# A change to a kernel

A Trainium2 kernel in Tile. Each change is traced through the code before it is run; then its result is given, and at the end why.

## The inputs

From the reference program:

~~~python
D_MODEL = 1024
BATCH = 1
SEQ = 512
DEPTH = 2
DEC_BATCH = 1
DEC_SEQ = 32
PAST_LEN = 1024
CHUNK = 64
N_A_LAYERS = DEPTH // 2
N_B_LAYERS = DEPTH - N_A_LAYERS
PLE_DIM = 256
D_FF = 2816
NORM_EPS = 1e-6
SSM_EXPAND = 2
D_INNER = SSM_EXPAND * D_MODEL
SSM_HEAD_DIM = 64
SSM_HEADS = D_INNER // SSM_HEAD_DIM
SSM_GROUPS = 4
SSM_HEADS_PER_GROUP = SSM_HEADS // SSM_GROUPS
D_STATE = 128
CONV_W = 4
CONV_DIM = D_INNER + 2 * SSM_GROUPS * D_STATE
IN_DIM = D_INNER + CONV_DIM + SSM_HEADS
SSD_CHUNK = CHUNK
SB_HEAD_DIM = 64
SB_HEADS = D_MODEL // SB_HEAD_DIM
SB_KV_HEADS = 4
SB_Q_PER_KV = SB_HEADS // SB_KV_HEADS
Q_BLOCK = 128
kernel_name = "yoco_mamba2_stickbreak_stream_step"
~~~

The reference program's inputs, by name, type and shape:

~~~text
x_prompt: float32 [1, 512, 1024]
x_sample: float32 [1, 32, 1024]
p_prompt: float32 [2, 1, 512, 256]
p_sample: float32 [2, 1, 32, 256]
state_ssm: float32 [1, 1, 32, 64, 128]
state_conv: float32 [1, 1, 3, 3072]
cache_k: float32 [1, 1024, 4, 64]
cache_v: float32 [1, 1024, 4, 64]
ffn_norm: float32 [2, 2, 1024]
ffn_w_gate: float32 [2, 2, 1024, 2816]
ffn_w_up: float32 [2, 2, 1024, 2816]
ffn_w_down: float32 [2, 2, 2816, 1024]
mix_norm: float32 [2, 1024]
ssm_w_in: float32 [1, 1024, 5152]
ssm_conv_w: float32 [1, 4, 3072]
ssm_conv_b: float32 [1, 3072]
ssm_dt_bias: float32 [1, 32]
ssm_a_log: float32 [1, 32]
ssm_d: float32 [1, 32]
ssm_norm: float32 [1, 2048]
ssm_w_out: float32 [1, 2048, 1024]
kv_norm: float32 [1024]
w_k: float32 [1024, 256]
w_v: float32 [1024, 256]
sb_w_q: float32 [1, 1024, 1024]
sb_w_o: float32 [1, 1024, 1024]
ple_norm: float32 [2, 1024]
ple_w_gate: float32 [2, 1024, 1024]
ple_w_proj: float32 [2, 256, 1024]
final_norm: float32 [1024]
~~~

## The kernel

This version passes the check below. Parts that the changes do not touch are left out, as marked.

~~~python
import concourse.bass as bass
import concourse.tile as tile
from concourse import mybir
F32 = mybir.dt.float32
F32R = mybir.dt.float32r
BF16 = mybir.dt.bfloat16
AF = mybir.ActivationFunctionType
ALU = mybir.AluOpType
P = 128
D = 1024
KC = D // P
TP = 512
TS = 32
T = TP + TS
H = T // 2
FF = 2816
NF = FF // P
GROUPS = ((0, 8), (8, 16), (16, 22))
NG = 4
NCH = 4
W = 547
SOFF = 515
PAST = 1024
EPS = 1e-6
BIG = -1.0e30
SP = 5
NORMS = {"f00": 0, "f01": 1, "f10": 2, "f11": 3, "m0": 4, "m1": 5, "kv": 6, "p0": 7, "p1": 8, "fin": 9}
def _body(tc, io):
    nc = tc.nc
    V, S, G, TE = nc.vector, nc.scalar, nc.gpsimd, nc.tensor
    from contextlib import ExitStack
    with ExitStack() as ctx:
        const = ctx.enter_context(tc.tile_pool(name="const", bufs=1))
        pool = ctx.enter_context(tc.tile_pool(name="pool", bufs=1))
        def halves(ap):
            return ap.rearrange("p (a b) -> p a b", a=2)
        xg = {}
        def open_xg():
            xg["st"] = ExitStack()
            xg["pool"] = xg["st"].enter_context(tc.tile_pool(name="xg", bufs=1, side="right", reuse_waits="tile"))
        open_xg()
        ctx.callback(lambda: xg["st"].close())
        gains = const.tile([P, 10, KC], F32, name="gains")
        nc.sync.dma_start(gains, io["gains"])
        x = [pool.tile([P, T], F32, tag=f"x{c}", name=f"x{c}") for c in range(KC)]
        vecs = const.tile([P, 24 * 4 + 24 + 16 + 16 + 2], F32, name="vecs")
# ... lines 47 to 53 left out
        hist = const.tile([P, 24, 3], F32, name="hist")
        nc.scalar.dma_start(hist, io["hist"])
        ones = const.tile([P, P], F32, name="ones")
        V.memset(ones, 1.0)
        epsb = const.tile([P, 1], F32, name="epsb")
        V.memset(epsb, EPS)
        ident = const.tile([P, P], F32, name="ident")
        G.affine_select(out=ident, in_=ones, compare_op=ALU.is_equal, fill=0.0, base=0, pattern=[[-1, P]], channel_multiplier=1)
        upper = const.tile([P, P], F32, name="upper")
        G.affine_select(out=upper, in_=ones, compare_op=ALU.is_ge, fill=0.0, base=0, pattern=[[1, P]], channel_multiplier=-1)
        identb = const.tile([P, P], BF16, name="identb")
        V.tensor_copy(identb, ident)
        def fetch_w(ap, n):
            raw = pool.tile([P, 1024], F32, tag="wraw", name="wraw", bufs=2)
            nc.sync.dma_start(raw[:, :n], ap)
            return raw
        def load_w(ap, n, eng=None, raw=None):
            if raw is None:
                raw = fetch_w(ap, n)
            hi = pool.tile([P, 1024], F32R, tag="whi", name="whi", bufs=2)
            S.activation(hi[:, :n], raw[:, :n], AF.Copy)
            lo = pool.tile([P, 1024], F32R, tag="wlo", name="wlo", bufs=2)
            (eng or V).tensor_tensor(out=lo[:, :n], in0=raw[:, :n], in1=hi[:, :n].bitcast(F32), op=ALU.subtract)
            return hi, lo
        def product(ps, wgt, xs, first=True, last=True, off=0):
            hi, lo = wgt
            n = len(xs)
            for k, (xh, xl) in enumerate(xs):
                wh = hi[:, off + k * P:off + (k + 1) * P]
                wl = lo[:, off + k * P:off + (k + 1) * P]
                steps = ((wh, xh), (wh, xl), (wl, xh))
                for j, (w, v) in enumerate(steps):
                    for a in range(2):
                        TE.matmul(ps[:, a, :H], w, v[:, a * H:(a + 1) * H],
                                  start=first and k == 0 and j == 0, stop=last and k == n - 1 and j == 2)
        def split(dst_hi, dst_lo, src):
            S.activation(dst_hi, src, AF.Copy)
            V.tensor_tensor(out=dst_lo, in0=src, in1=dst_hi.bitcast(F32), op=ALU.subtract)
# ... lines 92 to 96 left out
        class Norm:
            def __init__(self, name, ring=None, share=None):
                self.g = NORMS[name]
                self.name = name
                self.ring = ring
                self.share = share
                self.parts = [None] * KC
                self.acc = None
            def chunk(self, c):
                if self.ring is None:
                    h = xg["pool"].tile([P, T], F32R, tag=f"xh{c}", name=f"xh{c}")
                    l = xg["pool"].tile([P, T], F32R, tag=f"xl{c}", name=f"xl{c}")
                else:
                    h, l = self.ring()
                if self.share is None:
                    tag = "sq" if self.acc is not None else "acc"
                    sq = pool.tile([P, T], F32, tag=tag, name=tag, bufs=2 if tag == "sq" else 1)
# ... lines 114 to 121 left out
                self.parts[c] = (h, l)
            def scale(self, psum):
                if self.share is not None:
                    self.r = self.share.r
                else:
                    self.r = rsqrt_of(psum, [self.acc], D)
                return self.r
        def rsqrt_of(psum, accs, n, tag="r"):
# ... lines 130 to 133 left out
            y = pool.tile([P, T], F32, tag="sq", name="ry", bufs=2)
            S.activation(halves(y[:, :]), ps[:, :, :H], AF.Abs_reciprocal_sqrt, bias=epsb, scale=1.0 / n)
            m = pool.tile([P, T], F32, tag="sq", name="rm", bufs=2)
# ... lines 137 to 139 left out
            r = pool.tile([P, T], F32, tag=tag, name=tag)
            V.scalar_tensor_tensor(out=r, in0=m, scalar=1.5, in1=y, op0=ALU.add, op1=ALU.mult)
            return r
        def ffn(i, norm, after, psum, tmp, ring):
            r = None
            for lo_f, hi_f in GROUPS:
                hs = []
                for f in range(lo_f, hi_f):
# ... lines 148 to 156 left out
                    t = tmp.tile([P, T], F32, tag="ft", name="ft", bufs=2)
                    V.tensor_tensor(out=halves(t[:, :]), in0=pg[:, :, :H], in1=rv, op=ALU.mult)
                    S.activation(t, t, AF.Silu)
                    u = tmp.tile([P, T], F32, tag="fu", name="fu", bufs=2)
# ... lines 161 to 174 left out
        def ple_inputs(i, tmp):
            pr = tmp.tile([P, 2, T], F32, tag="plr", name="plr", bufs=1)
            nc.scalar.dma_start(pr, io["p"][i])
            ph = tmp.tile([P, 2, T], F32R, tag="plh", name="plh", bufs=1)
            pl = tmp.tile([P, 2, T], F32R, tag="pll", name="pll", bufs=1)
            split(ph, pl, pr)
            return [(ph[:, k, :], pl[:, k, :]) for k in range(2)]
        def ple(i, norm, after, psum, tmp):
            ps_in = ple_inputs(i, tmp)
            prj = tmp.tile([P, KC, T], F32, tag="plp", name="plp")
# ... lines 185 to 191 left out
            for m in range(KC):
# ... lines 193 to 197 left out
                t = tmp.tile([P, T], F32, tag="ft", name="ft", bufs=2)
# ... lines 199 to 203 left out
        def mamba(norm, after):
            with tc.tile_pool(name="mt", bufs=1, reuse_waits="tile") as tmp, \
                    tc.tile_pool(name="mp", bufs=2, space=bass.MemoryType.PSUM, reuse_waits="tile") as pm, \
                    tc.tile_pool(name="ma", bufs=4, space=bass.MemoryType.PSUM, reuse_waits="tile") as pa, \
                    tc.tile_pool(name="md", bufs=1, space=bass.MemoryType.DRAM) as pd:
                def psum():
                    return pm.tile([P, 2, 512], F32, tag="mm", name="mm")
                def aux():
                    return pa.tile([P, 512], F32, tag="aux", name="aux")
# ... lines 213 to 217 left out
                def hm(name, tag, bufs):
                    return tmp.tile([32, T], F32, tag=tag, name=name, bufs=bufs)
                acoef = const.tile([32, 1], F32, name="acoef")
# ... lines 221 to 254 left out
                acs_d = pd.tile([32, T], F32, name="acs_d")
                nc.scalar.dma_start(acs_d, acs)
                tok = tmp.tile([P, 5, 96], F32, tag="tok", name="tok")
# ... lines 258 to 262 left out
                cstate = tmp.tile([P, 24, 6], F32, tag="cstate", name="cstate")
                def conv_tile(j, unit, dst):
# ... lines 265 to 267 left out
                    u = tmp.tile([P, 550], F32, tag="cu", name="cu", bufs=2)
# ... lines 269 to 275 left out
                    cv = tmp.tile([P, W], F32, tag="cv", name="cv", bufs=2)
# ... lines 277 to 281 left out
                def in_proj(g):
                    o = {}
                    o["B"] = tmp.tile([P, W], F32, tag="B", name="B", bufs=2)
                    conv_tile(16 + g, 32 + g, o["B"])
                    o["C"] = tmp.tile([P, W], F32, tag="C", name="C", bufs=2)
                    conv_tile(20 + g, 36 + g, o["C"])
                    o["x"] = tmp.tile([P, 4, W], F32, tag="xs", name="xs", bufs=2)
                    for t in range(4):
                        conv_tile(4 * g + t, 16 + 4 * g + t, o["x"][:, t, :])
                    return o
                def in_proj_z(g):
                    z = tmp.tile([P, 4, T], F32, tag="z", name="z", bufs=1)
                    for t in range(4):
                        wgt = load_w(io["win"][4 * g + t], 1024)
                        ps = psum()
                        product(ps, wgt, norm.parts)
                        zt = tmp.tile([P, T], F32, tag="cv", name="zt", bufs=2)
                        V.tensor_tensor(out=halves(zt[:, :]), in0=ps[:, :, :H], in1=rv, op=ALU.mult)
                        S.activation(z[:, t, :], zt, AF.Silu)
                    return z
                def ssd(g, o):
                    y = tmp.tile([P, 4, T], F32, tag="y", name="y", bufs=1)
                    state = None
                    for c, (off, n) in enumerate(chunks):
# ... lines 306 to 308 left out
                        ab = tmp.tile([P, 8, n], F32, tag="ab", name="ab", bufs=2)
# ... lines 310 to 312 left out
                        cb = tmp.tile([P, P], F32, tag="cb", name="cb", bufs=1)
                        V.tensor_tensor(out=cb[:n, :n], in0=pc[:n, :n], in1=upper[:n, :n], op=ALU.mult)
                        ex = tmp.tile([P, 8, n], F32, tag="ex", name="ex", bufs=2)
# ... lines 316 to 322 left out
                        xd = tmp.tile([P, 8, 64], F32, tag="xd", name="xd", bufs=2)
                        V.tensor_tensor(out=xd[:n], in0=px[:n, :].rearrange("p (h d) -> p h d", d=64),
                                        in1=tok[:n, c, 32 + 8 * g:40 + 8 * g].unsqueeze(2).to_broadcast([n, 8, 64]), op=ALU.mult)
                        xw = tmp.tile([P, 8, 64], F32, tag="xw", name="xw", bufs=2)
# ... lines 327 to 330 left out
                        btok = tmp.tile([P, P], F32, tag="btok", name="btok", bufs=1)
                        V.tensor_copy(btok[:n, :], pb[:n, :P])
                        if sample:
                            state = tmp.tile([P, 8, 64], F32, tag="st", name="st", bufs=3)
                            nc.scalar.dma_start(state, io["ssm"][:, g * 512:(g + 1) * 512])
                        S.activation(ab, ab, AF.Exp)
                        fade = tmp.tile([P, 8, 1], F32, tag="fade", name="fade", bufs=2)
# ... lines 338 to 356 left out
                        new = tmp.tile([P, 8, 64], F32, tag="st", name="st", bufs=3)
# ... lines 358 to 369 left out
                def gnorm(g, y, z):
                    accs = []
                    for t in range(4):
                        (V if t % 2 else G).tensor_tensor(out=y[:, t, :], in0=y[:, t, :], in1=z[:, t, :], op=ALU.mult)
                        tag = "sq" if accs else "acc"
                        sq = pool.tile([P, T], F32, tag=tag, name=tag, bufs=2 if tag == "sq" else 1)
# ... lines 376 to 382 left out
                    for t in range(4):
                        V.scalar_tensor_tensor(out=y[:, t, :], in0=y[:, t, :], scalar=ssmg[:, 4 * g + t:4 * g + t + 1], in1=rg,
                                               op0=ALU.mult, op1=ALU.mult)
                        h = tmp.tile([P, T], F32R, tag="yh", name="yh", bufs=4)
                        l = tmp.tile([P, T], F32R, tag="yl", name="yl", bufs=4)
                        split(h, l, y[:, t, :])
                        parts.append((h, l))
                    return parts
                def out_proj(g, parts):
                    for m in range(KC):
                        if m % 2 == 0:
                            wgt = load_w(io["wout"][g, m // 2], 1024)
                        ps = psum()
                        product(ps, wgt, parts, off=(m % 2) * 512)
                        V.tensor_tensor(out=halves(x[m][:, :]), in0=ps[:, :, :H], in1=halves(x[m][:, :]), op=ALU.add)
                        if g == NG - 1:
                            after(m)
                cur = in_proj(0)
                waiting = None
                for g in range(NG):
                    y = ssd(g, cur)
                    if g + 1 < NG:
                        cur = in_proj(g + 1)
                    if waiting is not None:
                        out_proj(g - 1, waiting)
                    waiting = gnorm(g, y, in_proj_z(g))
                out_proj(NG - 1, waiting)
                nc.scalar.dma_start(io["conv"], cstate)
        def keys(norm, psum, tmp, kvp):
            kT, vT, vtok, kk, kl = [], [], [], [], []
            r = None
            for a in range(2):
                for which, lst in ((0, kT), (1, vT)):
# ... lines 416 to 420 left out
                    t = (tmp if which else kvp).tile([P, T], F32, tag=f"kv{which}{a}", name=f"kv{which}{a}")
# ... lines 422 to 424 left out
            for a in range(2):
                both = []
                low = kvp.tile([P, TP], F32R, name=f"kl{a}")
                for b in range(2):
                    own, other = slice(64 * b, 64 * b + 64), slice(64 - 64 * b, 128 - 64 * b)
                    t = kvp.tile([P, TP], F32R, name=f"kk{a}{b}")
                    S.activation(t[own, :], kT[a][own, :TP], AF.Copy)
                    V.tensor_tensor(out=low[own, :], in0=kT[a][own, :TP], in1=t[own, :].bitcast(F32), op=ALU.subtract)
                    S.activation(t[other, :], kT[a][own, :TP], AF.Copy)
                    both.append(t)
                kk.append(both)
                kl.append(low)
            for blk in range(5):
                n = P if blk < 4 else TS
                ps = psum()
                for a in range(2):
                    TE.transpose(ps[:n, 0, a * P:(a + 1) * P], vT[a][:, blk * P:blk * P + n], ident)
                t = kvp.tile([P, 256], F32, name=f"vt{blk}")
                V.tensor_copy(t[:n, :], ps[:n, 0, :256])
                vtok.append(t)
            return kT, kk, kl, vtok
        def attention(norm, after, kT, kk, kl, vtok):
            with ExitStack() as keep, \
                    tc.tile_pool(name="ap", bufs=1, space=bass.MemoryType.PSUM, reuse_waits="tile") as pp:
                qp = keep.enter_context(tc.tile_pool(name="aq", bufs=1, reuse_waits="tile"))
                def psum(tag="mm"):
                    return pp.tile([P, 2, 512], F32, tag=tag, name=tag, bufs=2 if tag == "z" else 1)
                qT = [qp.tile([P, 4, T], F32, name=f"qT{a}") for a in range(2)]
                def queries(a):
                    for c in range(4 * a, 4 * a + 4):
                        wgt = load_w(io["wq"][c], 1024)
                        ps = psum("z" if c in (1, 2) else "mm")
                        product(ps, wgt, norm.parts)
                        if c == 0:
                            norm.scale(lambda: psum("z"))
                        V.scalar_tensor_tensor(out=halves(qT[a][:, c % 4, :]), in0=ps[:, :, :H], scalar=0.125,
                                               in1=halves(norm.r[:, :]), op0=ALU.mult, op1=ALU.mult)
                def mix(a, tmp, tags):
                    parts = []
                    for e in range(4):
                        h = tmp.tile([P, T], F32R, name=f"oh{a}{e}")
                        l = tmp.tile([P, T], F32R, name=f"ol{a}{e}")
                        for i in range(2):
                            cols = slice(i * H, (i + 1) * H)
                            split(h[:, cols], l[:, cols], qT[a][:, e, cols])
                        parts.append((h, l))
                    for m in range(KC):
                        wgt = load_w(io["wo"][m, :, 512 * a:512 * a + 512], 512)
                        ps = psum(tags[m % len(tags)])
                        product(ps, wgt, parts)
                        V.tensor_tensor(out=halves(x[m][:, :]), in0=ps[:, :, :H], in1=halves(x[m][:, :]), op=ALU.add)
                        if a == 1:
                            after(m)
                with tc.tile_pool(name="at", bufs=1, reuse_waits="tile") as tmp:
                    ntri = tmp.tile([P, P], F32R, name="ntri")
                    nones = tmp.tile([P, P], F32R, name="nones")
                    tri = tmp.tile([P, P], F32, name="tri")
# ... lines 482 to 484 left out
                    mask = tmp.tile([P, 4, P], BF16, name="mask")
                    G.memset(mask, 0.0)
                    G.affine_select(out=mask, in_=mask, compare_op=ALU.is_gt, fill=BIG, base=0, pattern=[[0, 4], [1, P]], channel_multiplier=-1)
                    masks = tmp.tile([TS, 8, TS], BF16, name="masks")
                    G.memset(masks, 0.0)
                    G.affine_select(out=masks, in_=masks, compare_op=ALU.is_gt, fill=BIG, base=0, pattern=[[0, 8], [1, TS]], channel_multiplier=-1)
                    mask = mask[:, :, :].rearrange("p a b -> p (a b)")
                    masks = masks[:, :, :].rearrange("p a b -> p (a b)")
                    def query_parts(a):
                        qq = []
                        for b in range(2):
                            own, other = slice(64 * b, 64 * b + 64), slice(64 - 64 * b, 128 - 64 * b)
                            t = tmp.tile([P, 4, TP], F32R, tag=f"qq{b}", name=f"qq{b}")
                            for e in range(4):
                                S.activation(t[own, e, :], qT[a][own, e, :TP], AF.Copy)
                                V.tensor_tensor(out=t[other, e, :], in0=qT[a][own, e, :TP], in1=t[own, e, :].bitcast(F32), op=ALU.subtract)
                            qq.append(t)
                        return qq
                    turn = [0]
                    def softplus(t, z):
                        turn[0] += 1
                        if turn[0] % 2:
                            S.activation(t, z, AF.Abs)
                            S.activation(t, t, AF.Exp, scale=-1.0)
                            S.activation(t, t, AF.Ln, bias=1.0)
                            V.scalar_tensor_tensor(out=t, in0=z, scalar=0.0, in1=t, op0=ALU.max, op1=ALU.add)
                        else:
                            V.tensor_scalar(t, z, 40.0, None, op0=ALU.min)
                            S.activation(t, t, AF.Exp)
                            S.activation(t, t, AF.Ln, bias=1.0)
                            V.tensor_tensor(out=t, in0=z, in1=t, op=ALU.max)
                    def parts_tile(width):
                        return (tmp.tile([P, 2, width], F32R, tag="sh", name="sh", bufs=SP),
                                tmp.tile([P, 2, width], F32R, tag="sl", name="sl", bufs=SP))
                    def halve(sh, sl, t):
                        G.tensor_scalar(sh, t, 1.0, 0.0, op0=ALU.mult, op1=ALU.add)
                        V.tensor_tensor(out=sl, in0=t, in1=sh.bitcast(F32), op=ALU.subtract)
                    def add(out, lhsT, rhs, start=False, stop=False):
                        TE.matmul(out, lhsT, rhs, start=start, stop=stop, skip_group_check=True)
                    def cum(out, n, b, later, sh, sl):
                        for n2, h2, l2 in later:
                            add(out, nones[:n2, :n], h2[:n2, b, :])
                            add(out, nones[:n2, :n], l2[:n2, b, :])
                        add(out, ntri[:n, :n], sh[:n, b, :])
                        add(out, ntri[:n, :n], sl[:n, b, :], stop=True)
                    def prompt(a, qb, qq):
                        later = []
                        po = pp.tile([P, 512], F32, tag="o", name="o", bufs=2)
                        cols = slice(qb * P, (qb + 1) * P)
                        for kb in range(qb, -1, -1):
                            keys = slice(kb * P, (kb + 1) * P)
                            ps = psum("z")
                            sh, sl = parts_tile(512)
                            at = tmp.tile([P, 2, 512], F32, tag="at", name="at", bufs=2)
                            for b in range(2):
                                rows = slice(64 * b, 64 * b + 64)
                                z = ps[:, b, :]
                                zq = z.rearrange("p (e q) -> p e q", e=4)
                                add(zq, kk[a][b][:, keys], qq[b][:, :, cols], start=True)
                                add(zq, kl[a][rows, keys], qq[b][rows, :, cols])
                                if kb == qb:
                                    add(z, identb, mask)
                                t = tmp.tile([P, 512], F32, tag="zt", name="zt", bufs=3)
                                softplus(t, z)
                                halve(sh[:, b, :], sl[:, b, :], t)
                            for b in range(2):
                                cum(ps[:, b, :], P, b, later, sh, sl)
                                S.activation(at[:, b, :], ps[:, b, :], AF.Exp)
                            later.append((P, sh, sl))
                            for b in range(2):
                                kv = 2 * a + b
                                add(po[64 * b:64 * b + 64, :], vtok[kb][:, kv * 64:kv * 64 + 64], at[:, b, :],
                                    start=kb == qb, stop=kb == 0)
                        V.tensor_copy(qT[a][:, :, cols], po[:, :].rearrange("p (e q) -> p e q", e=4))
                    def sample(ax):
                        later = []
                        po = pp.tile([P, 512], F32, tag="o", name="o", bufs=2)
                        run = ax.tile([P, 2, 256], F32, name="run")
                        G.memset(run, 0.0)
                        for kb in range(PAST // P, -1, -1):
                            new = kb == PAST // P
                            n = TS if new else P
                            if not new:
                                kc = ax.tile([P, 2, P], F32, tag="kc", name="kc", bufs=3)
                                nc.scalar.dma_start(kc, io["kc"][:, :, kb * P:(kb + 1) * P])
                                vc = ax.tile([P, 256], F32, tag="vc", name="vc", bufs=3)
                                nc.scalar.dma_start(vc, io["vc"][:, kb, :])
                            ps = psum("z")
                            for a in range(2):
                                for b in range(2):
                                    rows = slice(64 * b, 64 * b + 64)
                                    key = kT[a][rows, TP:T] if new else kc[rows, a, :]
                                    add(ps[:n, b, a * P:(a + 1) * P].rearrange("p (e q) -> p e q", e=4), key, qT[a][rows, :, TP:T], start=a == 0)
                            if new:
                                for b in range(2):
                                    add(ps[:n, b, :256], identb[:n, :n], masks)
                            z = ps[:n, :, :256]
                            t = tmp.tile([P, 2, 256], F32, tag="zt", name="zt", bufs=3)
                            softplus(t[:n], z)
                            sh, sl = parts_tile(256)
                            halve(sh[:n], sl[:n], t[:n])
                            for b in range(2):
                                cum(ps[:n, b, :256], n, b, later, sh, sl)
                            at = tmp.tile([P, 2, 256], F32, tag="at", name="at", bufs=2)
                            S.activation(at[:n], z, AF.Exp)
                            if kb > 0:
                                G.tensor_tensor(out=run[:n], in0=run[:n], in1=t[:n], op=ALU.add)
                                rh, rl = parts_tile(256)
                                halve(rh, rl, run)
                                later = [(P, rh, rl)]
                            for a in range(2):
                                for b in range(2):
                                    kv = 2 * a + b
                                    vv = vtok[4][:TS, kv * 64:kv * 64 + 64] if new else vc[:, kv * 64:kv * 64 + 64]
                                    add(po[64 * b:64 * b + 64, a * P:(a + 1) * P], vv, at[:n, b, a * P:(a + 1) * P],
                                        start=new and a == 0, stop=kb == 0)
                        for a in range(2):
                            V.tensor_copy(qT[a][:, :, TP:T], po[:, a * P:(a + 1) * P].rearrange("p (e q) -> p e q", e=4))
                    queries(0)
                    tc.keep_in_program_order(S.preload_act_table_set("natural_log_exp_and_others"))
                    qq = query_parts(0)
                    for qb in (3, 0, 2, 1):
                        prompt(0, qb, qq)
                    queries(1)
                    xg["st"].close()
                    with tc.tile_pool(name="ax", bufs=1, reuse_waits="tile") as ax:
                        sample(ax)
                        qq = query_parts(1)
                        for qb in (3, 0, 2, 1):
                            prompt(1, qb, qq)
                        mix(0, ax, ("mm",))
                open_xg()
                op = keep.enter_context(tc.tile_pool(name="ao", bufs=1, reuse_waits="tile"))
                mix(1, op, ("mm", "z", "z"))
        def phase():
            st = ExitStack()
            tmp = st.enter_context(tc.tile_pool(name="ff", bufs=1, reuse_waits="tile"))
            pp = st.enter_context(tc.tile_pool(name="fp", bufs=4, space=bass.MemoryType.PSUM, reuse_waits="tile"))
            def psum():
                return pp.tile([P, 2, 512], F32, tag="mm", name="mm")
            def ring():
                return (tmp.tile([P, T], F32R, tag="hh", name="hh", bufs=12),
                        tmp.tile([P, T], F32R, tag="hl", name="hl", bufs=12))
            return st, psum, tmp, ring
        n00 = Norm("f00")
        for c in range(KC):
            n00.chunk(c)
        st, psum, tmp, ring = phase()
        nm0 = Norm("m0")
        ffn(0, n00, nm0.chunk, psum, tmp, ring)
        st.close()
        n01 = Norm("f01")
        mamba(nm0, n01.chunk)
        kvp = ctx.enter_context(tc.tile_pool(name="kvp", bufs=1, reuse_waits="tile"))
        st, psum, tmp, ring = phase()
        np0 = Norm("p0", ring=ring)
        ffn(1, n01, np0.chunk, psum, tmp, ring)
# ... lines 642 to 652 left out
        st, psum, tmp, ring = phase()
# ... lines 654 to 656 left out
        def last(c):
            tag = "sq" if fin["acc"] is not None else "acc"
            sq = pool.tile([P, T], F32, tag=tag, name=tag, bufs=2 if tag == "sq" else 1)
            S.activation(sq, x[c], AF.Square)
            if fin["acc"] is None:
                fin["acc"] = sq
            else:
                V.tensor_tensor(out=fin["acc"], in0=fin["acc"], in1=sq, op=ALU.add)
        ple(1, np1, last, psum, tmp)
        r = rsqrt_of(psum, [fin["acc"]], D)
        for c in range(KC):
            o = tmp.tile([P, T], F32, tag="out", name="out", bufs=4)
# ... lines 669 to 671 left out
def kernel(**inputs):
# ... lines 673 to 675 left out
    g = {k: np.asarray(v) for k, v in inputs.items()}
    def units(w):
        k, m = w.shape
        return w.reshape(k // P, P, m // P, P).transpose(2, 1, 0, 3).reshape(m // P, P, k)
    def rows(v):
        v = v.reshape(v.shape[:-1] + (v.shape[-1] // P, P))
        return np.moveaxis(v, -1, 0)
# ... lines 683 to 707 left out
    wq = g["sb_w_q"][0].reshape(D, 2, 2, 4, 64).transpose(0, 1, 3, 2, 4).reshape(D, D)
    a["wq"] = units(wq)
    wo = g["sb_w_o"][0].reshape(2, 2, 4, 64, D).transpose(0, 2, 1, 3, 4).reshape(D, D)
# ... lines 711 to 717 left out
    arrays, io = {}, {}
    for name, v in a.items():
        v = np.ascontiguousarray(v)
        arrays["in_" + name] = v
        io[name] = nc.dram_tensor("in_" + name, v.shape, mybir.dt.from_np(v.dtype), kind="ExternalInput").ap()
    for name, shape in outs.items():
        io[name] = nc.dram_tensor("out_" + name, shape, F32, kind="ExternalOutput").ap()
# ... lines 725 to 728 left out
    def state(v):
        return np.ascontiguousarray(v.reshape(P, 32, 64).transpose(1, 2, 0))[None, None]
    conv = r["out_conv"].transpose(2, 1, 0).reshape(6, 3072)
    kv = r["out_kv_out"].transpose(0, 3, 1, 2).reshape(2, T, 4, 64)
# ... lines 733 to 736 left out
~~~

## The check

Each version is built for the chip and then run in the instruction-level simulator with its race detector on. The run must end, and the outputs must be finite and agree with the reference within bounds. A version can fail by a data race, a semaphore race, a deadlock, NaN or inf, wrong values, a read of memory that it has not written, or a refusal by the build. The simulator fills memory that was never written with NaN and refuses most reads of bytes that still belong to an earlier tile. Tile gives a tile its slot at its first write; tiles of one tag take their slots in the order in which the code first writes them, while other ready work may be reordered; a deadlock over slots is found when the kernel is built. The race detector takes semaphore waits and drains, with what follows from them, as order. Queue order serves between TensorE's matmuls and transposes, except in the row-tile case below; on another engine it does not order a compute instruction's write after an earlier compute instruction's read, whatever the distance. It also counts as data races, when nothing orders them, two engines on one PSUM bank and 32-partition quadrant, reads included; two matmuls from different row tiles of one tiling mode into one bank and quadrant; and two Pool instructions in which different Q7 cores both read or both write the same 16 partitions, the cores being counted from each operand's start partition. A wait on an engine's compute instruction covers its earlier compute instructions. Most reads of SBUF or PSUM bytes last written under another tensor's name are refused, padding included.

## Change 1, to the kernel above

~~~diff
--- before.py
+++ after.py
@@ -24,10 +24,40 @@
 EPS = 1e-6
 BIG = -1.0e30
 SP = 5
+ORDERED = "TVSG"
 NORMS = {"f00": 0, "f01": 1, "f10": 2, "f11": 3, "m0": 4, "m1": 5, "kv": 6, "p0": 7, "p1": 8, "fin": 9}
+class Weave:
+    def __init__(self):
+        self.now, self.parts = 0.0, []
+    def add(self, gen):
+        self.parts.append([gen, 0.0])
+    def run(self):
+        while self.parts:
+            part = next((p for p in self.parts if p[1] <= self.now), None)
+            if part is None:
+                self.now = min(p[1] for p in self.parts)
+                continue
+            try:
+                cost, wait = next(part[0])
+                self.now += cost
+                part[1] = self.now + wait
+            except StopIteration:
+                self.parts.remove(part)
+POLL = (0.0, 0.25)
 def _body(tc, io):
     nc = tc.nc
-    V, S, G, TE = nc.vector, nc.scalar, nc.gpsimd, nc.tensor
+    ordered = set()
+    class Engine:
+        def __init__(self, name, engine):
+            self.name, self.engine = name, engine
+        def __getattr__(self, op):
+            def emit(*args, **kw):
+                ins = getattr(self.engine, op)(*args, **kw)
+                if self.name in ordered:
+                    tc.keep_in_program_order(ins)
+                return ins
+            return emit
+    V, S, G, TE = (Engine(n, e) for n, e in (("V", nc.vector), ("S", nc.scalar), ("G", nc.gpsimd), ("T", nc.tensor)))
     from contextlib import ExitStack
     with ExitStack() as ctx:
         const = ctx.enter_context(tc.tile_pool(name="const", bufs=1))
@@ -447,34 +477,29 @@
             with ExitStack() as keep, \
                     tc.tile_pool(name="ap", bufs=1, space=bass.MemoryType.PSUM, reuse_waits="tile") as pp:
                 qp = keep.enter_context(tc.tile_pool(name="aq", bufs=1, reuse_waits="tile"))
-                def psum(tag="mm"):
-                    return pp.tile([P, 2, 512], F32, tag=tag, name=tag, bufs=2 if tag == "z" else 1)
                 qT = [qp.tile([P, 4, T], F32, name=f"qT{a}") for a in range(2)]
-                def queries(a):
-                    for c in range(4 * a, 4 * a + 4):
-                        wgt = load_w(io["wq"][c], 1024)
-                        ps = psum("z" if c in (1, 2) else "mm")
-                        product(ps, wgt, norm.parts)
-                        if c == 0:
-                            norm.scale(lambda: psum("z"))
-                        V.scalar_tensor_tensor(out=halves(qT[a][:, c % 4, :]), in0=ps[:, :, :H], scalar=0.125,
-                                               in1=halves(norm.r[:, :]), op0=ALU.mult, op1=ALU.mult)
-                def mix(a, tmp, tags):
-                    parts = []
-                    for e in range(4):
-                        h = tmp.tile([P, T], F32R, name=f"oh{a}{e}")
-                        l = tmp.tile([P, T], F32R, name=f"ol{a}{e}")
-                        for i in range(2):
-                            cols = slice(i * H, (i + 1) * H)
-                            split(h[:, cols], l[:, cols], qT[a][:, e, cols])
-                        parts.append((h, l))
-                    for m in range(KC):
-                        wgt = load_w(io["wo"][m, :, 512 * a:512 * a + 512], 512)
-                        ps = psum(tags[m % len(tags)])
-                        product(ps, wgt, parts)
-                        V.tensor_tensor(out=halves(x[m][:, :]), in0=ps[:, :, :H], in1=halves(x[m][:, :]), op=ALU.add)
-                        if a == 1:
-                            after(m)
+                def logits():
+                    return pp.tile([P, 2, 512], F32, tag="z", name="z", bufs=3)
+                def bank(tag):
+                    return pp.tile([P, 512], F32, tag=tag, name=tag, bufs=1)
+                def query(c, a, ps, i):
+                    cols = slice(i * H, (i + 1) * H)
+                    V.scalar_tensor_tensor(out=qT[a][:, c % 4, cols], in0=ps, scalar=0.125, in1=norm.r[:, cols],
+                                           op0=ALU.mult, op1=ALU.mult)
+                def half_product(ps, wgt, parts, i):
+                    hi, lo = wgt
+                    for k, (xh, xl) in enumerate(parts):
+                        wh, wl = hi[:, k * P:(k + 1) * P], lo[:, k * P:(k + 1) * P]
+                        for j, (w, v) in enumerate(((wh, xh), (wh, xl), (wl, xh))):
+                            TE.matmul(ps[:, :H], w, v[:, i * H:(i + 1) * H], start=k == 0 and j == 0, stop=k == len(parts) - 1 and j == 2)
+                        yield 0.35, 0.0
+                def split_o(tmp, a, e):
+                    h = tmp.tile([P, T], F32R, name=f"oh{a}{e}")
+                    l = tmp.tile([P, T], F32R, name=f"ol{a}{e}")
+                    for i in range(2):
+                        cols = slice(i * H, (i + 1) * H)
+                        split(h[:, cols], l[:, cols], qT[a][:, e, cols])
+                    return h, l
                 with tc.tile_pool(name="at", bufs=1, reuse_waits="tile") as tmp:
                     ntri = tmp.tile([P, P], F32R, name="ntri")
                     nones = tmp.tile([P, P], F32R, name="nones")
@@ -527,95 +552,177 @@
                             add(out, nones[:n2, :n], l2[:n2, b, :])
                         add(out, ntri[:n, :n], sh[:n, b, :])
                         add(out, ntri[:n, :n], sl[:n, b, :], stop=True)
-                    def prompt(a, qb, qq):
-                        later = []
-                        po = pp.tile([P, 512], F32, tag="o", name="o", bufs=2)
-                        cols = slice(qb * P, (qb + 1) * P)
-                        for kb in range(qb, -1, -1):
-                            keys = slice(kb * P, (kb + 1) * P)
-                            ps = psum("z")
-                            sh, sl = parts_tile(512)
-                            at = tmp.tile([P, 2, 512], F32, tag="at", name="at", bufs=2)
+                    now = {"units": 0, "parts": 0, "o": True, "done": set()}
+                    def unit(a, qb, kb, st):
+                        while now["units"] == 3 or now["parts"] == SP or f"q{a}" not in now["done"]:
+                            yield POLL
+                        now["units"] += 1
+                        now["parts"] += 1
+                        cols, keys = slice(qb * P, (qb + 1) * P), slice(kb * P, (kb + 1) * P)
+                        ps = logits()
+                        sh, sl = parts_tile(512)
+                        for b in range(2):
+                            rows = slice(64 * b, 64 * b + 64)
+                            zq = ps[:, b, :].rearrange("p (e q) -> p e q", e=4)
+                            add(zq, kk[a][b][:, keys], qq[a][b][:, :, cols], start=True)
+                            add(zq, kl[a][rows, keys], qq[a][b][rows, :, cols])
+                            if kb == qb:
+                                add(ps[:, b, :], identb, mask)
+                        for b in range(2):
+                            t = tmp.tile([P, 512], F32, tag="zt", name="zt", bufs=4)
+                            softplus(t, ps[:, b, :])
+                            halve(sh[:, b, :], sl[:, b, :], t)
+                        st["later"].append((P, sh, sl))
+                        if kb == 0:
+                            now["done"].add(f"z{a}{qb}")
+                        yield 1.3 if kb == qb else 0.86, 6.5
+                        at = tmp.tile([P, 2, 512], F32, tag="at", name="at", bufs=2)
+                        for b in range(2):
+                            cum(ps[:, b, :], P, b, st["later"][:qb - kb], sh, sl)
+                            S.activation(at[:, b, :], ps[:, b, :], AF.Exp)
+                        now["units"] -= 1
+                        if kb == 0:
+                            now["parts"] -= qb + 1
+                        yield 0.86 * (1 + qb - kb), 1.3
+                        while st["next"] != kb or (kb == qb and not now["o"]):
+                            yield POLL
+                        if kb == qb:
+                            now["o"] = False
+                            st["o"] = bank("o")
+                        for b in range(2):
+                            kv = 2 * a + b
+                            add(st["o"][64 * b:64 * b + 64, :], vtok[kb][:, kv * 64:kv * 64 + 64], at[:, b, :], start=kb == qb, stop=kb == 0)
+                        st["next"] -= 1
+                        if kb == 0:
+                            V.tensor_copy(qT[a][:, :, cols], st["o"][:, :].rearrange("p (e q) -> p e q", e=4))
+                            now["o"] = True
+                            now["done"].add(f"o{a}{qb}")
+                        yield 0.86, 0.0
+                    def sample_unit(kb, st):
+                        while now["units"] == 3 or now["parts"] >= SP - 1 or "ax" not in now:
+                            yield POLL
+                        ax = now["ax"]
+                        now["units"] += 1
+                        now["parts"] += 2
+                        new = kb == PAST // P
+                        n = TS if new else P
+                        if not new:
+                            kc = ax.tile([P, 2, P], F32, tag="kc", name="kc", bufs=3)
+                            nc.sync.dma_start(kc, io["kc"][:, :, kb * P:(kb + 1) * P])
+                            vc = ax.tile([P, 256], F32, tag="vc", name="vc", bufs=3)
+                            nc.sync.dma_start(vc, io["vc"][:, kb, :])
+                        ps = logits()
+                        for a in range(2):
                             for b in range(2):
                                 rows = slice(64 * b, 64 * b + 64)
-                                z = ps[:, b, :]
-                                zq = z.rearrange("p (e q) -> p e q", e=4)
-                                add(zq, kk[a][b][:, keys], qq[b][:, :, cols], start=True)
-                                add(zq, kl[a][rows, keys], qq[b][rows, :, cols])
-                                if kb == qb:
-                                    add(z, identb, mask)
-                                t = tmp.tile([P, 512], F32, tag="zt", name="zt", bufs=3)
-                                softplus(t, z)
-                                halve(sh[:, b, :], sl[:, b, :], t)
+                                key = kT[a][rows, TP:T] if new else kc[rows, a, :]
+                                add(ps[:n, b, a * P:(a + 1) * P].rearrange("p (e q) -> p e q", e=4), key, qT[a][rows, :, TP:T], start=a == 0)
+                        if new:
                             for b in range(2):
-                                cum(ps[:, b, :], P, b, later, sh, sl)
-                                S.activation(at[:, b, :], ps[:, b, :], AF.Exp)
-                            later.append((P, sh, sl))
+                                add(ps[:n, b, :256], identb[:n, :n], masks)
+                        z = ps[:n, :, :256]
+                        t = tmp.tile([P, 2, 256], F32, tag="zt", name="zt", bufs=4)
+                        softplus(t[:n], z)
+                        sh, sl = parts_tile(256)
+                        halve(sh[:n], sl[:n], t[:n])
+                        later = st["later"]
+                        if new:
+                            st["run"] = ax.tile([P, 2, 256], F32, name="run")
+                            G.memset(st["run"], 0.0)
+                        if kb > 0:
+                            run = st["run"]
+                            G.tensor_tensor(out=run[:n], in0=run[:n], in1=t[:n], op=ALU.add)
+                            rh, rl = parts_tile(256)
+                            halve(rh, rl, run)
+                            st["later"] = [(P, rh, rl)]
+                        yield 0.9, 5.5
+                        for b in range(2):
+                            cum(ps[:n, b, :256], n, b, later, sh, sl)
+                        at = tmp.tile([P, 2, 256], F32, tag="at", name="at", bufs=2)
+                        S.activation(at[:n], z, AF.Exp)
+                        now["units"] -= 1
+                        now["parts"] -= 1 if new else 3 if kb == 0 else 2
+                        yield 0.9, 1.0
+                        while st["next"] != kb or (new and not now["o"]):
+                            yield POLL
+                        if new:
+                            now["o"] = False
+                            st["o"] = bank("o")
+                        po = st["o"]
+                        for a in range(2):
                             for b in range(2):
                                 kv = 2 * a + b
-                                add(po[64 * b:64 * b + 64, :], vtok[kb][:, kv * 64:kv * 64 + 64], at[:, b, :],
-                                    start=kb == qb, stop=kb == 0)
-                        V.tensor_copy(qT[a][:, :, cols], po[:, :].rearrange("p (e q) -> p e q", e=4))
-                    def sample(ax):
-                        later = []
-                        po = pp.tile([P, 512], F32, tag="o", name="o", bufs=2)
-                        run = ax.tile([P, 2, 256], F32, name="run")
-                        G.memset(run, 0.0)
-                        for kb in range(PAST // P, -1, -1):
-                            new = kb == PAST // P
-                            n = TS if new else P
-                            if not new:
-                                kc = ax.tile([P, 2, P], F32, tag="kc", name="kc", bufs=3)
-                                nc.scalar.dma_start(kc, io["kc"][:, :, kb * P:(kb + 1) * P])
-                                vc = ax.tile([P, 256], F32, tag="vc", name="vc", bufs=3)
-                                nc.scalar.dma_start(vc, io["vc"][:, kb, :])
-                            ps = psum("z")
+                                vv = vtok[4][:TS, kv * 64:kv * 64 + 64] if new else vc[:, kv * 64:kv * 64 + 64]
+                                add(po[64 * b:64 * b + 64, a * P:(a + 1) * P], vv, at[:n, b, a * P:(a + 1) * P], start=new and a == 0, stop=kb == 0)
+                        st["next"] -= 1
+                        if kb == 0:
                             for a in range(2):
-                                for b in range(2):
-                                    rows = slice(64 * b, 64 * b + 64)
-                                    key = kT[a][rows, TP:T] if new else kc[rows, a, :]
-                                    add(ps[:n, b, a * P:(a + 1) * P].rearrange("p (e q) -> p e q", e=4), key, qT[a][rows, :, TP:T], start=a == 0)
-                            if new:
-                                for b in range(2):
-                                    add(ps[:n, b, :256], identb[:n, :n], masks)
-                            z = ps[:n, :, :256]
-                            t = tmp.tile([P, 2, 256], F32, tag="zt", name="zt", bufs=3)
-                            softplus(t[:n], z)
-                            sh, sl = parts_tile(256)
-                            halve(sh[:n], sl[:n], t[:n])
-                            for b in range(2):
-                                cum(ps[:n, b, :256], n, b, later, sh, sl)
-                            at = tmp.tile([P, 2, 256], F32, tag="at", name="at", bufs=2)
-                            S.activation(at[:n], z, AF.Exp)
-                            if kb > 0:
-                                G.tensor_tensor(out=run[:n], in0=run[:n], in1=t[:n], op=ALU.add)
-                                rh, rl = parts_tile(256)
-                                halve(rh, rl, run)
-                                later = [(P, rh, rl)]
-                            for a in range(2):
-                                for b in range(2):
-                                    kv = 2 * a + b
-                                    vv = vtok[4][:TS, kv * 64:kv * 64 + 64] if new else vc[:, kv * 64:kv * 64 + 64]
-                                    add(po[64 * b:64 * b + 64, a * P:(a + 1) * P], vv, at[:n, b, a * P:(a + 1) * P],
-                                        start=new and a == 0, stop=kb == 0)
+                                V.tensor_copy(qT[a][:, :, TP:T], po[:, a * P:(a + 1) * P].rearrange("p (e q) -> p e q", e=4))
+                            now["o"] = True
+                            now["done"].add("s")
+                        yield 0.43, 0.0
+                    def later_queries():
+                        for c in range(4, KC):
+                            wgt = load_w(io["wq"][c], 1024)
+                            for i in range(2):
+                                ps = bank("f")
+                                yield from half_product(ps, wgt, norm.parts, i)
+                                query(c, 1, ps[:, :H], i)
+                        xg["st"].close()
+                        now["ax"] = keep2.enter_context(tc.tile_pool(name="ax", bufs=1, reuse_waits="tile"))
+                        while not all(f"z0{qb}" in now["done"] for qb in range(4)):
+                            yield POLL
+                        qq.append(query_parts(1))
+                        yield 0.0, 6.0
+                        now["done"].add("q1")
+                    def first_mix():
+                        while "s" not in now["done"] or not all(f"o0{qb}" in now["done"] for qb in range(4)):
+                            yield POLL
+                        parts = [split_o(now["ax"], 0, e) for e in range(4)]
+                        yield 0.0, 3.0
+                        for m in range(KC):
+                            wgt = load_w(io["wo"][m, :, :512], 512)
+                            for i in range(2):
+                                ps = bank("f")
+                                yield from half_product(ps, wgt, parts, i)
+                                cols = slice(i * H, (i + 1) * H)
+                                V.tensor_tensor(out=x[m][:, cols], in0=ps[:, :H], in1=x[m][:, cols], op=ALU.add)
+                    for c in range(4):
+                        wgt = load_w(io["wq"][c], 1024)
+                        ps = logits()
+                        product(ps, wgt, norm.parts)
+                        if c == 0:
+                            norm.scale(logits)
+                        for i in range(2):
+                            query(c, 0, ps[:, i, :H], i)
+                    tc.keep_in_program_order(S.preload_act_table_set("natural_log_exp_and_others"))
+                    qq = [query_parts(0)]
+                    now["done"].add("q0")
+                    ordered.update(ORDERED)
+                    with ExitStack() as keep2:
+                        weave = Weave()
                         for a in range(2):
-                            V.tensor_copy(qT[a][:, :, TP:T], po[:, a * P:(a + 1) * P].rearrange("p (e q) -> p e q", e=4))
-                    queries(0)
-                    tc.keep_in_program_order(S.preload_act_table_set("natural_log_exp_and_others"))
-                    qq = query_parts(0)
-                    for qb in (3, 0, 2, 1):
-                        prompt(0, qb, qq)
-                    queries(1)
-                    xg["st"].close()
-                    with tc.tile_pool(name="ax", bufs=1, reuse_waits="tile") as ax:
-                        sample(ax)
-                        qq = query_parts(1)
-                        for qb in (3, 0, 2, 1):
-                            prompt(1, qb, qq)
-                        mix(0, ax, ("mm",))
+                            for qb in (3, 0, 2, 1):
+                                st = {"later": [], "next": qb}
+                                for kb in range(qb, -1, -1):
+                                    weave.add(unit(a, qb, kb, st))
+                            if a == 0:
+                                st = {"later": [], "next": PAST // P}
+                                for kb in range(PAST // P, -1, -1):
+                                    weave.add(sample_unit(kb, st))
+                        weave.add(later_queries())
+                        weave.add(first_mix())
+                        weave.run()
+                    ordered.clear()
                 open_xg()
                 op = keep.enter_context(tc.tile_pool(name="ao", bufs=1, reuse_waits="tile"))
-                mix(1, op, ("mm", "z", "z"))
+                parts = [split_o(op, 1, e) for e in range(4)]
+                for m in range(KC):
+                    wgt = load_w(io["wo"][m, :, 512:], 512)
+                    ps = logits()
+                    product(ps, wgt, parts)
+                    V.tensor_tensor(out=halves(x[m][:, :]), in0=ps[:, :, :H], in1=halves(x[m][:, :]), op=ALU.add)
+                    after(m)
         def phase():
             st = ExitStack()
             tmp = st.enter_context(tc.tile_pool(name="ff", bufs=1, reuse_waits="tile"))
~~~

### Trace

1. The diff, hunk by hunk.
 - `ORDERED`, `Weave`, `POLL`: a Python-time scheduler that fixes emission order; no memory touched.
 - `Engine` wraps the four engines; while `ordered` is filled, each instruction goes through `tc.keep_in_program_order`.
 - PSUM pool `ap`: `z` with 3 bufs of two banks, `o` with 1 bank, `f` with 1 bank; `mm` is gone.
 - `query`, `half_product`, `split_o` replace `queries` and `mix`, one half of the columns at a time.
 - `unit` and `sample_unit` split into three phases with counters `units`, `parts`, `o`; `zt` goes to 4 bufs; `at` stays at 2; `sh`/`sl` stay at `SP` = 5; kc/vc move to the sync queue.
 - `later_queries`, `first_mix`, the weave loop, and the last mix through `logits()`.

2. PSUM space. 3×2 + 1 + 1 = 8 banks, exactly the 8 per partition. The old form was 2 + 4 + 2 = 8. It fits. SBUF grows by one `zt` slot, 512 fp32 = 2 KiB per partition; the total cannot be formed because parts are left out.

3. Does a half product damage accumulation? `half_product` writes `ps[:, :H]`, 272 fp32 = 1088 bytes, in its own `f` bank, with start on the first matmul only. No second group is open there. Closed by `start=k == 0 and j == 0`.

4. Could phase 1 of one stream run out of order, so that `st["later"][:qb - kb]` takes wrong entries? Resources are released in steps that end in a cost of at least 0.43, longer than the 0.25 poll. So every poller is ready after a release, and `next(p for p in self.parts ...)` takes the first in list order. Units of one stream are added with descending kb and share conditions, so `later` stays in order.

5. `parts` accounting. A prompt stream takes qb+1 and returns qb+1 at kb == 0. The sample takes 2 at kb = 8 and returns 1, then 2 and 2, and at the end 2 and 3: net 0. At most 5 `sh`/`sl` tiles are live at emission. At kb == 0 the extra 2 is one too many counted, which is harmless.

6. `units` limits the `z` tag to 3 live tiles, decremented after the last reader, the Exp into `at`, is emitted. No `z` tile is requested ahead of that release. It holds.

7. Which counter limits `at`? The tile is `tag="at", name="at", bufs=2`, first written in phase 2 by `S.activation(at[:, b, :], ps[:, b, :], AF.Exp)`, and last read in phase 3 by the `add` into `st["o"]`. Between them stands `while st["next"] != kb or (kb == qb and not now["o"])`. Nothing counts `at`. Can three be live? The weave has to be run by hand.

8. First trips, a = 0. Phase 1 of (3,3), (3,2), (3,1) ends at 1.3, 2.16, 3.02; ready at 7.8, 8.66, 9.52. `later_queries` fills in 0.35 steps. At 7.92, (3,3) does phase 2 (to 8.78), (3,2) phase 2 (to 10.5), then (3,3) phase 3 takes `o` (to 11.36). Live `at`: 1. Then (3,1) phase 2 to 13.94: live 2; (3,2) phase 3 to 14.8. (3,0) starts, (3,1) phase 3, then (0,0) starts, with parts = 5.

9. Middle of a = 0. (3,0) phase 2 from about 22.4 to 25.8, (0,0) phase 2 to 26.7: live 2. (2,2) phase 1, then (3,0) and (0,0) phase 3. Later (2,1) and (2,0) phase 2: live 2, then (2,1) phase 3 first. (1,1) and (1,0) follow alone. Never three here; the first half is sound. (1,0) ends at about 54.4 and frees `o`.

10. `later_queries` has 4·2·8 = 64 steps, ending at about 58.6. It sets `ax`, emits `query_parts(1)` and yields `0.0, 6.0`, so `q1` comes at about 64.6. Sample kb = 8 does phase 1 to 59.5 (ready 65.0), kb = 7 to 60.4 (ready 65.9): parts = 4, units = 2. Sample kb = 6 is held by `now["parts"] >= SP - 1`.

11. At about 64.6 `q1` is done. With `q1` done, a prompt unit is stopped only by `now["units"] == 3` or `now["parts"] == SP`, and parts = 4, units = 2, so unit (a=1, qb=3, kb=3) starts before the sample's phase 2: parts 5, ready at 72.4. Sample 8 and 7 then do phase 2 (parts 4, then 2), sample 6 starts (parts 4), sample 8 takes `o` (`now["o"] = False`), sample 7 does phase 3. Parts = 4 and units = 2 again, so unit (1,3,2) starts: parts 5, ready at about 77.8.

12. At 72.4, (1,3,3) does phase 2 and writes `at` A. Its phase 3 needs `o`, which the sample holds until kb == 0. Sample 6 does phase 2 at about 74.1 with the second slot (live 2: A and its own), parts fall to 3, sample 5 starts (parts 5, ready about 81.4). Sample 6's phase 3 returns its slot: live 1, A.

13. At 77.8, (1,3,2) does phase 2 and writes `at` B. Its phase 3 waits for `st["next"] == 2`, behind (1,3,3). Live 2: A and B, both waiting on `o`. At about 81.4 sample 5 does phase 2 and emits `S.activation(at[:n], z, AF.Exp)` into a third `at` tile C.

14. Is there any way for C to get a slot? A and B are released by the matmuls of (1,3,3) and (1,3,2) into their `o` tile. These are emitted after sample kb = 0's phase 3, and that follows sample 5's phase 3, whose matmul reads C. TensorE is in `ORDERED`, so A's read stays behind C's read. Even without that order, their `bank("o")` has 1 buf, still owned by the sample until its `V.tensor_copy` after kb == 0. C's write waits for A or B to be read; those reads wait for the sample to end; the sample waits for C. This is a cycle, independent of engine speeds, since emission order is fixed in Python.

15. Does small drift in the times undo it? The sample needs nine units with at most two in flight, while prompt units are admitted at parts = 4 where sample units are not. Two of them finish phase 2 well before the sample ends, and their waits are 6.5 against a sample of many such rounds. The finding does not hang on fractions.

16. Remaining places. The Python loop itself ends: the `o` lock is always released, since phases 1 and 2 need no `o`. `tmp` tag `qq` is rewritten only after all `z0` phases are emitted. kc/vc on the sync queue are Tile-tracked reads; at most two sample units are in flight against 3 bufs. `ps[:, i, :H]` in `query` reads what `product` wrote. Nothing else closes badly in the printed lines.

17. Weighing. No build refusal or race is seen to come earlier. The cycle over the two `at` slots is certain once the program is emitted in this order, and slot deadlocks are found when the kernel is built, before any value is computed. The forecast is a deadlock.

Verdict before the run: it deadlocks (chance of passing: 5 in 100).

### Result

The version deadlocked.

~~~text
DeadlockException: Deadlock detected!
Tile wraw_19775 (needed by I-19776, InstDMACopy from kernel.py::98) is waiting for a slot of tag 'wraw' (without tag= or offset=, a tile's tag is its name) of pool 'pool' (bufs=2); all of that tag's slots are held by wraw_19612, wraw_19646.
Tile vc_19293 (needed by I-19294, InstDMACopy from kernel.py::613) is waiting for a slot of tag 'vc' (without tag= or offset=, a tile's tag is its name) of pool 'ax' (bufs=3); all of that tag's slots are held by vc_19171, vc_19219, vc_19256.
Tile at_19215 (needed by I-19216, InstActivation from kernel.py::55) is waiting for a slot of tag 'at' (without tag= or offset=, a tile's tag is its name) of pool 'at' (bufs=2); all of that tag's slots are held by at_19152, at_19196.
Tile kc_19365 (needed by I-19366, InstDMACopy from kernel.py::611) is waiting for a slot of tag 'kc' (without tag= or offset=, a tile's tag is its name) of pool 'ax' (bufs=3); all of that tag's slots are held by kc_19254, kc_19291, kc_19328.
If the tiles on a line above must be live at the same time, raise bufs= for their tag or give some of them another tag.
  line 832, in kernel: with tile.TileContext(nc) as tc:
~~~

## Trying a fix

Step 14 found this: `at_19215`, sample 5's tile, waits on `at_19152` and `at_19196`, held by prompt units queued for `o`; the `vc`, `kc` and `wraw` lines follow. A repair must admit second-half prompts only behind the sample's last unit, and count `at`.

~~~diff
--- before.py
+++ after.py
@@ -553,7 +553,7 @@
                         add(out, ntri[:n, :n], sh[:n, b, :])
                         add(out, ntri[:n, :n], sl[:n, b, :], stop=True)
-                    now = {"units": 0, "parts": 0, "o": True, "done": set()}
+                    now = {"units": 0, "parts": 0, "at": 0, "o": True, "done": set()}
                     def unit(a, qb, kb, st):
-                        while now["units"] == 3 or now["parts"] == SP or f"q{a}" not in now["done"]:
+                        while now["units"] == 3 or now["parts"] == SP or f"q{a}" not in now["done"] or (a == 1 and "zs" not in now["done"]):
                             yield POLL
                         now["units"] += 1
@@ -577,4 +577,7 @@
                             now["done"].add(f"z{a}{qb}")
                         yield 1.3 if kb == qb else 0.86, 6.5
+                        while now["at"] == 2:
+                            yield POLL
+                        now["at"] += 1
                         at = tmp.tile([P, 2, 512], F32, tag="at", name="at", bufs=2)
                         for b in range(2):
@@ -593,4 +596,5 @@
                             kv = 2 * a + b
                             add(st["o"][64 * b:64 * b + 64, :], vtok[kb][:, kv * 64:kv * 64 + 64], at[:, b, :], start=kb == qb, stop=kb == 0)
+                        now["at"] -= 1
                         st["next"] -= 1
                         if kb == 0:
@@ -636,5 +640,10 @@
                             halve(rh, rl, run)
                             st["later"] = [(P, rh, rl)]
+                        if kb == 0:
+                            now["done"].add("zs")
                         yield 0.9, 5.5
+                        while now["at"] == 2:
+                            yield POLL
+                        now["at"] += 1
                         for b in range(2):
                             cum(ps[:n, b, :256], n, b, later, sh, sl)
@@ -655,4 +664,5 @@
                                 vv = vtok[4][:TS, kv * 64:kv * 64 + 64] if new else vc[:, kv * 64:kv * 64 + 64]
                                 add(po[64 * b:64 * b + 64, a * P:(a + 1) * P], vv, at[:n, b, a * P:(a + 1) * P], start=new and a == 0, stop=kb == 0)
+                        now["at"] -= 1
                         st["next"] -= 1
                         if kb == 0:
~~~

Sample 0 waits 5.5 and a later prompt 6.5, so `at` is filled in the order in which `o` is used, and the count keeps two live. The holders can therefore always finish, and the Python loop ends. No tile is added. The risk is a fault that the deadlock hid: a race or deadlock in the ordered queues. The margin favours a pass. Chance of passing: 77 in 100.

The patched version passed the check.

The pass confirms that the deadlock is gone; the patched version was not run on a chip. It adds more order than needed: holding phase 1 of every `a = 1` prompt unit until `zs` gives up their overlap with all of the sample except what is left after sample 0's phase 1. "A repair must admit" is too strong, since claiming `at` in the order in which `o` is used, with the count kept, would do. "sample 5's tile" is likely; the message prints no unit. Neither gate was tested alone.

## Why change 1 failed

Where more tiles of a tag are claimed than it has slots, at least one holder must be freeable without the next claimant; in the patched version, claims in the order in which the holders finish, with a count that keeps two live, ensure that. The cycle here follows from fixed queue order and the single `o` bank, and the message bears it out. The earlier kernel wrote and read `at` within one trip, with the sample emitted apart from the prompts.

On a chip. The build stops while the instructions are being ordered, so no program exists and nothing reaches a chip.

The trace in hindsight. Steps 7 and 10 to 14 decided it, and their cause agrees with the message.

Step 4 is false in "Resources are released in steps that end in a cost of at least 0.43": `ax` is set before `yield 0.0, 6.0`, and `q1` is added as the generator ends, at no cost.

Step 10 is false in "Sample kb = 8 does phase 1 to 59.5 (ready 65.0), kb = 7 to 60.4 (ready 65.9)". The sample units polled just before `ax` was set, at about 58.56, and poll again 0.25 later, so these are about 59.7 (ready 65.2) and 60.6 (ready 66.1). Unit (1,3,3) still starts before their phase 2, at about 64.6, and the order of the later steps is unchanged.

Step 11 is false in "ready at about 77.8". Sample phase 3 costs 0.43, from `yield 0.43, 0.0`, so from 68.6 two of them end at about 69.46 and unit (1,3,2) is ready at about 76.8. Step 13 repeats it in "At 77.8". It is still before 81.4, so the finding stands.

Step 16 is false in "at most two sample units are in flight", and step 15 in the same count: at about 67.7 sample 6 starts while samples 8 and 7 still wait for phase 3, as step 11 has it. Sample 8 loads no `kc` or `vc`, so the three bufs still suffice for what is in flight.

The first result settles that emission ended, as step 16 said. Step 2 left the SBUF total open; the pass of the patched version, which adds no tile, shows that it fits.

To carry over. When a kernel's units are split into phases and interleaved by a Python scheduler, check each tag held from one phase to the next for a counter or order of its own, and whether its holders wait for anything that the next claimant's stream still owns.
